# A change to a kernel

A Trainium2 kernel in raw Bass. Each change is traced through the code before it is run; then its result is given, and at the end why.

## The inputs

From the reference program:

~~~python
D_MODEL = 1024
BATCH = 1
SEQ = 512
DEPTH = 1
N_MEM = 256
POOL_WIDTH = D_MODEL
POOL_WINDOWS = (2, 4, 8, 16)
POOL_GROUPS = len(POOL_WINDOWS)
POOL_GROUP_DIM = POOL_WIDTH // POOL_GROUPS
LRU_WIDTH = D_MODEL
LRU_HEADS = 8
LRU_HEAD_DIM = LRU_WIDTH // LRU_HEADS
LRU_CONV = 4
LRU_C = 8.0
SCONV_WIDTH = D_MODEL
SCONV_K = 3
N_BRANCH = 3
SPLIT_POINTS = (POOL_WIDTH,
                POOL_WIDTH + LRU_WIDTH,
                POOL_WIDTH + LRU_WIDTH + SCONV_WIDTH,
                POOL_WIDTH + LRU_WIDTH + 2 * SCONV_WIDTH,
                POOL_WIDTH + LRU_WIDTH + 3 * SCONV_WIDTH)
IN_COLS = POOL_WIDTH + LRU_WIDTH + 3 * SCONV_WIDTH + N_BRANCH * D_MODEL
X_HEADS = 4
X_HEAD_DIM = D_MODEL // X_HEADS
D_FF = -(-8 * D_MODEL // (3 * 256)) * 256
ALPHA = (2 * DEPTH) ** 0.25
BETA = (8 * DEPTH) ** -0.25
LN_EPS = 1e-5
kernel_name = "hybrid_pool_rglru_shortconv_deepnorm"
~~~

The reference program's inputs, by name, type and shape:

~~~text
x: float32 [1, 512, 1024]
mem: float32 [1, 256, 1024]
w_in: float32 [1, 1024, 8192]
b_in: float32 [1, 8192]
pool_w: float32 [1, 4, 256, 256]
pool_scale: float32 [1, 1024]
lru_conv_w: float32 [1, 4, 1024]
lru_conv_b: float32 [1, 1024]
lru_w_r: float32 [1, 8, 128, 128]
lru_b_r: float32 [1, 1024]
lru_w_i: float32 [1, 8, 128, 128]
lru_b_i: float32 [1, 1024]
lru_lambda: float32 [1, 1024]
lru_w_out: float32 [1, 1024, 1024]
sconv_w: float32 [1, 3, 1024]
sconv_w_out: float32 [1, 1024, 1024]
w_mix_out: float32 [1, 1024, 1024]
xa_w_q: float32 [1, 1024, 1024]
xa_w_k: float32 [1, 1024, 1024]
xa_w_v: float32 [1, 1024, 1024]
xa_w_o: float32 [1, 1024, 1024]
ffn_w_gate: float32 [1, 1024, 2816]
ffn_w_up: float32 [1, 1024, 2816]
ffn_w_down: float32 [1, 2816, 1024]
ln_g: float32 [1, 3, 1024]
ln_b: float32 [1, 3, 1024]
~~~

## The kernel

This version passes the check below. Parts that the changes do not touch are left out, as marked.

~~~python
from contextlib import ExitStack
import concourse.bass as bass
from concourse import mybir
ALU = mybir.AluOpType
ACT = mybir.ActivationFunctionType
AX = mybir.AxisListType
F32 = mybir.dt.float32
F32R = mybir.dt.float32r
P = 128
# ... lines 10 to 15 stand in the diff
LRU_TAPS = 4
SCONV_TAPS = 3
TINY = 2.0 ** -100
(B_POOL, B_LRU, B_B, B_C, B_H, B_GATE0, B_GATE1, B_GATE2, POOL_SCALE, LRU_W0, LRU_W1, LRU_W2, LRU_W3,
 LRU_B, RATE_R_B, RATE_I_B, LAMBDA, SC_W0, SC_W1, SC_W2, DECAY, DECAY_EXP) = range(22)
class Signal:
    def __init__(self, sem, credit=0):
        self.sem, self.credit = sem, credit
    def done(self, n):
        return n + (1 + self.credit)
def hybrid_layer(nc, x, mem, w_in, b_in, pool_w, pool_scale, lru_conv_w, lru_conv_b, lru_w_r, lru_b_r,
                 lru_w_i, lru_b_i, lru_lambda, lru_w_out, sconv_w, sconv_w_out, w_mix_out, xa_w_q,
                 xa_w_k, xa_w_v, xa_w_o, ffn_w_gate, ffn_w_up, ffn_w_down, ln_g, ln_b, out):
    _, SEQ, D = x.shape
# ... lines 30 to 33 left out
    KT = D // P
# ... lines 35 to 37 left out
    HEADS = 4
    HD = D // HEADS
    SCORE_SCALE = float(HD) ** -0.5
    GROUPS = len(POOL_WINDOWS)
    COLS = 2048 // KT
    HALF = D // 2
    assert DEPTH == 1 and SEQ == 512 and COLS == 256 and HD == 256 and D == 1024
    A_BODY, G_BODY = 12, 4
    A_ITERS = GROUPS
    B_SET, B_SETS, B_OUTS = 7, 6, 16
    B_STEPS = 1 + B_SET * B_SETS + B_OUTS - 1
    F_FIRST, F_SET, F_SETS = 4, 7, (HT - 2) // 2
    F_STEPS = F_FIRST + F_SET * F_SETS
    HEAD_STEPS = 6
    A0 = 0
    B0 = A0 + A_BODY * A_ITERS
    C0 = B0 + B_STEPS
    D0 = C0 + KT
    E0 = D0 + HEAD_STEPS * HEADS
    F0 = E0 + KT
# ... lines 58 to 63 left out
    with ExitStack() as ctx:
        def sb(name, shape, dt=F32, where=ctx):
            return where.enter_context(nc.sbuf_tensor(name, shape, dt))
# ... lines 67 to 75 stand in the diff
        dev = sb("dev", [P, TT])
        eps = sb("eps", [P, 1])
        rstd = sb("rstd", [P, TT])
        row_max = sb("row_max", [P, TT])
# ... lines 80 to 86 stand in the diff
        with ExitStack() as scope:
            xq = sb("xq", [P, KT, SEQ], F32, scope)
        xT_h = sb("xT_h", [P, KT, SEQ], F32R)
# ... lines 90 to 97 stand in the diff
        act32 = sb("act32", [P, KT, SEQ])
        sb("past_xb", [P, 64])
# ... lines 100 to 122 left out
        with ExitStack() as scope:
            sb("to_rows", [P, 4 * TILES], F32, scope)
            rows = sb("rows", [P, 2, P], F32, scope)
            tok1 = sb("tok1", [P, POOL_PAD], F32, scope)
# ... lines 127 to 140 left out
            cnv_l = sb("cnv_l", [P, KT, SEQ], F32R, scope)
        with ExitStack() as scope:
# ... lines 143 to 148 stand in the diff
            sb("to_memT", [P, T_AT + 16 - 4 * TILES - MT * D], F32, scope)
            memT_h = sb("memT_h", [P, KT, M], F32R, scope)
# ... lines 151 to 155 left out
        st_h = sb("st_h", [P, SPLIT_SLOTS, SEQ], F32R)
        st_l = sb("st_l", [P, SPLIT_SLOTS, SEQ], F32R)
        gb = sb("gb", [P, 2, D])
        xnat = sb("xnat", [P, TT, D])
        with ExitStack() as scope:
            sb("to_xc", [P, 48], F32, scope)
            xc = sb("xc", [P, 2, 4, 256], F32R, scope)
# ... lines 163 to 170 stand in the diff
        qT_l = sb("qT_l", [P, 2, SEQ], F32R)
        probs = sb("probs", [P, TT, M])
        scaled = probs[:].rearrange("p t m -> p (t m)")
        with ExitStack() as scope:
            sb("to_x12", [P, 2 * SEQ + 1024 + 48], F32, scope)
# ... lines 176 to 184 stand in the diff
        rows_in_act = ctx.enter_context(nc.semaphore("rows_in_act"))
        first_in = ctx.enter_context(nc.semaphore("first_in"))
# ... lines 187 to 197 left out
        weights_used = signal("weights_used", SPLIT_SLOTS)
# ... lines 199 to 205 left out
        w_hi = signal("w_hi")
# ... lines 207 to 279 left out
        LOADS = {"A": (0, 0, 3, 2), "C": (12, 8, 0, 0), "D": (14, 10, 0, 0),
                 "E": (20, 16, 0, 0), "F": (22, 18, 0, 0), "G": (23, 19, 1, 1)}
        FIRST = {"A": A0, "B": B0, "C": C0, "D": D0, "E": E0, "F": F0, "G": G0}
        BODY = {"A": A_BODY, "B": 0, "C": 0, "D": 0, "E": 0, "F": 0, "G": G_BODY}
        def wait_raw(eng, phase, it, unit):
            per_body = BODY[phase] // 2
            if per_body and unit >= per_body:
                it, unit = it + 1, unit - per_body
            n = unit // 2 if not (phase == "A" and unit > S_UNIT) else (unit - unit % 2) // 2 - unit % 2
            before, each = LOADS[phase][unit % 2], LOADS[phase][2 + unit % 2]
            eng.wait_ge(raw_in[unit % 2], 16 * (it * each + (before + n + 1)))
        def step_no(phase, it, s):
            return it * BODY[phase] + (FIRST[phase] + s)
        def is_small(phase, s):
            return phase == "A" and s % A_BODY // 2 == S_UNIT
        def raw_part(phase, s):
            r, half = s // 2 % RAW_SLOTS, s % 2
            size = 512 if is_small(phase, s) else 1024
# ... lines 298 to 303 stand in the diff
        BT1, BT2 = (ta[:, 0], ta[:, 1]), (ta[:, 2], ta[:, 3])
        BT3, BT4 = (tb[:, 0], tb[:, 1]), (tb[:, 3], tb[:, 2])
        def quarter(n):
            return raw[:, n // 2, n % 2 * 1024:(n % 2 + 1) * 1024].rearrange("p (k n) -> p k n", k=4)
# ... lines 308 to 330 left out
        def b_step(s, product):
            if product == "P1":
                return 0 if s == 0 else 1 + B_SET * (s - 1) + 4
            return 1 + B_SET * s + "P5 P6 P2 P7 P1 P4 P3".split().index(product)
# ... lines 335 to 410 left out
        def param_rows():
            def tiles(w):
                return w.rearrange("o (t p) -> (o t) p", p=P)
            loads, at = [], 0
# ... lines 415 to 423 left out
        def _(sp):
            def load(phase, it, unit, *copies, sem=None):
                sp.wait_ge(w_lo.sem, w_lo.done(step_no(phase, it, 2 * unit - 3)))
                for dst, src in copies:
                    sp.dma_start(dst, src).then_inc(sem or raw_in[unit % 2], 16)
            def slot(unit):
# ... lines 430 to 434 left out
            for t in range(TT):
                sp.dma_start(act32[:].rearrange("p k s -> p (k s)")[:, t * D:(t + 1) * D],
                             x[0, t * P:(t + 1) * P, :]).then_inc(x_in[t], 16)
                if t == 1:
                    sp.dma_start(col_slot(0)[:, 0:KT // 2, :], cols(w_in, D)[:, 0:KT // 2, :]).then_inc(first_in, 16)
                if t == 2:
                    sp.dma_start(col_slot(0)[:, KT // 2:, :], cols(w_in, D)[:, KT // 2:, :]).then_inc(raw_in[0], 16)
# ... lines 442 to 463 left out
            def gate_load(dst, s, row, half, sem):
                src = cols(w_in, (5 + s // 2) * D + s % 2 * 2 * COLS + row * COLS)[:, 4 * half:4 * half + 4, :]
                sp.dma_start(dst, src).then_inc(sem, 16)
# ... lines 467 to 478 left out
            for s in range(1, B_SETS):
                sp.wait_ge(w_lo.sem, w_lo.done(B0 + b_step(s - 1, "P5")))
                sp.wait_ge(bs_sum.sem, bs_at(s - 1, 2))
                gate_load(b11(s), s, 0, 0, b11_in(s)[0])
                if s == 1:
                    sp.wait_ge(weights_used.sem, weights_used.done(B0 - 1))
                else:
                    sp.wait_ge(w_lo.sem, w_lo.done(B0 + b_step(s - 2, "P4")))
                gate_load(b22(s), s, 1, 1, b22_in(s)[0])
                sp.wait_ge(w_lo.sem, w_lo.done(B0 + b_step(s - 1, "P7")))
                gate_load(b21(s), s, 1, 0, b21_in(s)[0])
                sp.wait_ge(w_lo.sem, w_lo.done(B0 + b_step(s - 1, "P3")))
                gate_load(b12(s), s, 0, 1, b12_in(s)[0])
            sp.wait_ge(bs_sum.sem, bs_at(B_SETS - 1, 2))
            out_load(0)
            sp.wait_ge(w_lo.sem, w_lo.done(B0 + b_step(B_SETS - 1, "P7")))
            out_load(1)
            sp.wait_ge(bs_sum.sem, bs_at(B_SETS - 1, 4))
            out_load(2)
            sp.wait_ge(w_lo.sem, w_lo.done(B0 + b_step(B_SETS - 1, "P3")))
            out_load(3)
            for n in range(4, B_OUTS):
                before = [m for m in range(n) if out_quarter(m) == out_quarter(n)][-1]
                sp.wait_ge(w_lo.sem, w_lo.done(B0 + out_step_no(before)))
# ... lines 503 to 512 left out
            def block_load(dst, s, row, half, sem):
                w = (ffn_w_gate, ffn_w_up)[s % 2]
                src = cols(w, COLS + 2 * COLS * (s // 2) + COLS * row)[:, 4 * half:4 * half + 4, :]
                sp.dma_start(dst, src).then_inc(sem, 16)
# ... lines 517 to 528 left out
            for s in range(2, F_SETS):
                sp.wait_ge(s_sum.sem, s_at(s - 2, 4))
                sp.wait_ge(w_lo.sem, w_lo.done(F0 + f_step(s - 2, "P2")))
# ... lines 532 to 535 left out
                sp.wait_ge(w_lo.sem, w_lo.done(F0 + f_step(s - 1, "P1")))
# ... lines 537 to 541 left out
            sp.wait_ge(w_lo.sem, w_lo.done(F0 + f_step(F_SETS - 1, "P1")))
# ... lines 543 to 549 left out
            for t in range(TT):
                for n, part in enumerate((slice(0, HALF), slice(HALF, D)) if t == TT - 1 else (slice(0, D),)):
# ... lines 552 to 555 left out
        def _(pool):
# ... lines 557 to 559 left out
                                    pattern=[[-1, P]], channel_multiplier=1).then_inc(consts.sem, 1)
            nc.gpsimd.iota(tok1[:], pattern=[[1, POOL_PAD]], base=1, channel_multiplier=0,
                           allow_small_or_imprecise_dtypes=True).then_inc(consts.sem, 1)
# ... lines 563 to 572 stand in the diff
                for l in range(2):
                    j = i * 2 + l
# ... lines 575 to 577 left out
            pool.wait_ge(bc_sum.sem, bc_at(B_SETS - 1, "C12"))
            pool.dma_start(mem_nat[:], mem[0].rearrange("(t p) d -> p t d", p=P)).then_inc(mem_in, 16)
            pool.wait_ge(weights_used.sem, weights_used.done(C0 - 1))
            pool.wait_ge(out_add.sem, out_add.done(KT - 1))
            pool.dma_start(xnat[:], x[0].rearrange("(t p) d -> p t d", p=P)).then_inc(res_in, 16)
            def load_gb(n):
                pool.dma_start(gb[:, 0, :], ln_g[0, n:n + 1, :].broadcast_to([P, D])).then_inc(gb_in, 16)
                pool.dma_start(gb[:, 1, :], ln_b[0, n:n + 1, :].broadcast_to([P, D])).then_inc(gb_in, 16)
            load_gb(0)
            for n in POOL_STEPS:
                split("D", n)
            pool.wait_ge(ln_step.sem, ln_step.done(LN * TT - 1))
            load_gb(1)
            for n in POOL_STEPS:
                split("F", n)
# ... lines 593 to 596 left out
        def _(pe):
# ... lines 598 to 602 left out
                pe.wait_ge(w_lo.sem, w_lo.done(step_no(phase, it, s)))
            def col_unit(phase, it, unit, bank, mh, ml, width=SEQ, first=None):
# ... lines 605 to 611 stand in the diff
                                       h_[:, k, l * P:(l + 1) * P], l_[:, k, l * P:(l + 1) * P],
                                       mh[:, 4 * half + k, :], ml[:, 4 * half + k, :],
# ... lines 614 to 617 left out
            def turn(src, tile, bank, width=4):
                for half in range(2):
                    for n in range(width):
                        k = 4 * half + n
                        last = nc.tensor.transpose(ps[:, bank + half, n * P:(n + 1) * P],
                                                   src[:, tile, k * P:(k + 1) * P], ident[:])
# ... lines 624 to 637 left out
            def half_tokens(phase, unit, bank, part, between):
                tokens = slice(part * SEQ // 2, (part + 1) * SEQ // 2)
                for half in range(2):
# ... lines 641 to 647 stand in the diff
                            last = mm3(ps[:, bank + l, tokens],
                                       h_[:, k, l * P:(l + 1) * P], l_[:, k, l * P:(l + 1) * P],
# ... lines 650 to 654 left out
            def a_pass(i, first=False):
                j1 = i * 2 + 1
                if first:
                    pe.wait_ge(xt_lo.sem, xt_lo.done(3))
                    half_tokens("A", 0, 0, 0, {(0, 0): lambda: turn_x(TT - 1)})
# ... lines 660 to 677 left out
                h_, l_ = (w[:, 2, 0:512].rearrange("p (k n) -> p k n", k=2) for w in (wh, wl))
                for l in range(2):
                    for k in range(2):
                        last = mm3(ps[:, 6 + l, :], h_[:, k, l * P:(l + 1) * P], l_[:, k, l * P:(l + 1) * P],
                                   p_h[:, k, :], p_l[:, k, :], k == 0, k == 1)
                last.then_inc(weights_used.sem, 1)
                weights_ready("A", i, 7)
                pe.wait_ge(vr_lo.sem, vr_lo.done(j1))
                pe.wait_ge(u_full.sem, u_full.done(j1))
                for l in range(2):
                    for g in range(2):
                        at = (2 * g + l) * P
                        last = mm3(ps[:, 2 * l + g, :], wh[:, 3, at:at + P], wl[:, 3, at:at + P],
# ... lines 691 to 693 left out
                col_unit("A", i, 4, 4, xT_h, xT_l)
                pe.wait_ge(ypool.sem, ypool.done(j1))
                col_unit("A", i, 5, 6, xT_h, xT_l)
            a_pass(0, first=True)
            with pe.Fori(1, A_ITERS) as i:
# ... lines 699 to 705 stand in the diff
                        last = mm3(ps[:, bank, l * 256:(l + 1) * 256],
                                   h_[:, k, l * P:(l + 1) * P], l_[:, k, l * P:(l + 1) * P],
                                   mh[:, k, :], ml[:, k, :], fresh and l == 0 and k == 0, k == 3, shared=True)
                last.then_inc(weights_used.sem, 1)
            def gate_1(s):
                if s >= 2:
                    pe.wait_ge(gate_full.sem, gate_at(s - 2, "C21"))
                product("B", b_step(s, "P1"), ba_bank(s), x_part(0, 0), True)
            def out_half(c):
# ... lines 715 to 719 left out
                if c == 2:
                    pe.wait_ge(bc_sum.sem, bc_at(B_SETS - 2, "C11"))
                    pe.wait_ge(gate_full.sem, gate_at(B_SETS - 2, "C21"))
                if c == 4:
                    pe.wait_ge(bc_sum.sem, bc_at(B_SETS - 2, "C12"))
                    pe.wait_ge(gate_full.sem, gate_at(B_SETS - 1, "C21"))
                if c == 6:
                    pe.wait_ge(bc_sum.sem, bc_at(B_SETS - 1, "C12"))
                if c >= 8 and half == 0:
# ... lines 729 to 735 stand in the diff
                                   h_[:, k, l * P:(l + 1) * P], l_[:, k, l * P:(l + 1) * P],
                                   mh[:, 4 * half + k, :], ml[:, 4 * half + k, :],
# ... lines 738 to 741 left out
            for s in range(B_SETS):
# ... lines 743 to 748 left out
                product("B", b_step(s, "P5"), bd_bank(s), BT1, True)
# ... lines 750 to 776 left out
            def accumulate_half(phase, s, bank, t, half, start, stop):
                slot, w = s % SPLIT_SLOTS, ring(phase, s)
# ... lines 779 to 845 left out
            for h in range(HEADS):
# ... lines 847 to 853 left out
                col_unit("D", 0, 3 * h, 0, memT_h, memT_l, M)
# ... lines 855 to 859 left out
                for half in range(2):
                    s = 2 * (3 * h + 1) + half
# ... lines 862 to 868 stand in the diff
                            last = mm3(ps[:, 2 + m, 0:HD],
                                       memT_h[:, kk, m * P:(m + 1) * P], memT_l[:, kk, m * P:(m + 1) * P],
                                       h_[:, k, :], l_[:, k, :], kk == 0, kk == KT - 1)
# ... lines 872 to 877 left out
                col_unit("D", 0, 3 * h + 2, 4, xT_h, xT_l, first=q_first)
# ... lines 879 to 913 left out
            def first_group(unit, part, between):
                for half in range(2):
# ... lines 916 to 922 stand in the diff
                            last = mm3(ps[:, 2 + 2 * unit + l, part * 256:(part + 1) * 256],
                                       h_[:, k, l * P:(l + 1) * P], l_[:, k, l * P:(l + 1) * P],
# ... lines 925 to 998 left out
        def _(act):
            def split(phase, it, s):
                s += LOOKAHEAD
                act.wait_ge(weights_used.sem, weights_used.done(step_no(phase, it, s - SPLIT_SLOTS)))
                if is_small(phase, s):
                    act.wait_ge(small_in, 48 * (it + 1))
# ... lines 1005 to 1011 stand in the diff
                    nc.scalar.activation(dst[:, 4 * half:4 * half + 4, t * P:(t + 1) * P],
                                         ps[:, bank + half, :].rearrange("p (k q) -> p k q", k=4),
                                         ACT.Copy).then_inc(xt_hi.sem, 1)
            def turned_x(t, bank):
                for half in range(2):
                    act.wait_ge(xt_full.sem, xt_full.done(20 + 2 * t + half))
                    nc.scalar.activation(x_blocks[t // 2, half][0][:, :, t % 2 * P:(t % 2 + 1) * P],
                                         ps[:, bank + half, :].rearrange("p (k q) -> p k q", k=4),
                                         ACT.Copy).then_inc(xt_hi.sem, 1)
            def keep_x(t, bank):
                for half in range(2):
                    act.wait_ge(xt_lo.sem, xt_lo.done(20 + 2 * t + half))
                    nc.scalar.activation(xf[:, (X11, X21, X12, X22)[t // 2 * 2 + half], :, t % 2 * P:(t % 2 + 1) * P],
                                         ps[:, bank + half, :].rearrange("p (k q) -> p k q", k=4),
                                         ACT.Copy).then_inc(x_kept.sem, 1)
            def stage(source_ready, src, n, slot):
                source_ready()
                nc.scalar.activation(st_h[:, slot, :], src, ACT.Copy).then_inc(st_hi.sem, 1)
            def stage_c(k):
                stage(lambda: act.wait_ge(out_add.sem, out_add.done(KT + k)),
                      act32[:, k, :], k, k % SPLIT_SLOTS)
            def stage_e(k):
                stage(lambda: act.wait_ge(ot_full.sem, ot_full.done(k)), act32[:, k, :], k, k % SPLIT_SLOTS)
            def deviation(n, t, bank):
# ... lines 1036 to 1041 left out
                nc.scalar.activation(dev[:, t:t + 1], squares[:, t:t + 1], ACT.Sqrt, scale=1.0 / D,
# ... lines 1043 to 1045 left out
            for dst, src in param_rows()[:3]:
                act.dma_start(dst, src).then_inc(rows_in_act, 16)
            for t in range(TT):
# ... lines 1049 to 1058 stand in the diff
            def gate_chains(i):
                act.wait_ge(weights_used.sem, weights_used.done(step_no("A", i, 7)))
                act.wait_ge(lru_step.sem, lru_step.done(i * (2 * LRU) - 1))
                for l in range(2):
                    nc.scalar.activation(rt[l], ps[:, 2 * l, :], ACT.Sigmoid,
                                         bias=cur[:, RATE_R_B, l:l + 1]).then_inc(r_full.sem, 1)
                    nc.scalar.activation(ig[l], ps[:, 2 * l + 1, :], ACT.Sigmoid,
                                         bias=cur[:, RATE_I_B, l:l + 1]).then_inc(i_full.sem, 1)
                for l in range(2):
                    act.wait_ge(r_full.sem, r_full.done(i * 2 + l))
                    nc.scalar.activation(ae[l], rt[l], ACT.Exp,
                                         scale=cur[:, DECAY_EXP, l:l + 1]).then_inc(e_full.sem, 1)
                for l in range(2):
                    act.wait_ge(e_full.sem, e_full.done(i * 2 + l))
                    nc.scalar.activation(rt[l], rt[l], ACT.Tanh,
                                         scale=cur[:, DECAY, l:l + 1]).then_inc(t_full.sem, 1)
                for l in range(2):
                    act.wait_ge(lru_step.sem, lru_step.done(i * (2 * LRU) + l))
# ... lines 1077 to 1086 stand in the diff
                if product == "P1":
                    w_high("B", n, b11(s), b11_in(s))
                elif product == "P2":
                    w_high("B", n, b12(s), b12_in(s))
                elif product == "P4":
                    w_high("B", n, b22(s), b22_in(s))
                elif product == "P5":
                    w_high("B", n, bs1(s), (bs_sum.sem, bs_at(s, 1)))
                elif product == "P6":
                    w_high("B", n, b11(s), (bs_sum.sem, bs_at(s, 2)))
                elif product == "P7":
                    w_high("B", n, b21(s), (bs_sum.sem, bs_at(s, 3)))
                else:
                    w_high("B", n, b12(s), (bs_sum.sem, bs_at(s, 4)))
            def out_high(c):
                w_high("B", out_step_no(c), quarter(out_quarter(c)), out_in(c))
            def bt_high(n, dst, src):
                act.wait_ge(bt_sum.sem, bt_sum.done((2, 4, 7, 9)[n]))
                nc.scalar.activation(dst[0], tf[:, src], ACT.Copy).then_inc(bt_hi.sem, 1)
            def a_pass(i, last=False):
                for s in range(A_BODY):
                    if s and not (last and s >= A_BODY - LOOKAHEAD):
                        split("A", i, s)
                    if last and s == 8:
                        act.wait_ge(weights_used.sem, weights_used.done(step_no("A", i, 7)))
# ... lines 1112 to 1121 left out
                    if s in (2, 3):
# ... lines 1123 to 1126 left out
                        act.wait_ge(weights_used.sem, weights_used.done(step_no("A", i, 1)))
                        act.wait_ge(conv_step.sem, conv_step.done(j * CONV - 1))
                        nc.scalar.activation(zl[:, LRU_TAPS - 1:], ps[:, l, :], ACT.Identity,
                                             bias=cur[:, B_LRU, l:l + 1]).then_inc(zl_full.sem, 1)
                        act.wait_ge(zl_full.sem, zl_full.done(j))
                        act.wait_ge(iv_done.sem, iv_done.done(j - 2))
                        nc.scalar.activation(v[:, l, :], zl[:, 0:SEQ], ACT.Identity,
                                             scale=cur[:, LRU_W0, l:l + 1],
                                             bias=cur[:, LRU_B, l:l + 1]).then_inc(v_tap0.sem, 1)
                    if s in (3, 4):
                        j = i * 2 + (s - 3)
                        act.wait_ge(conv_step.sem, conv_step.done(j * CONV + 2))
                        nc.scalar.activation(vr_h[:, s - 3, :], v[:, s - 3, :], ACT.Copy).then_inc(vr_hi.sem, 1)
                    if s == 4:
                        act.wait_ge(weights_used.sem, weights_used.done(step_no("A", i, 3)))
                        for l in range(2):
                            j = i * 2 + l
                            act.wait_ge(pool_step.sem, pool_step.done(j * POOL - 4))
                            nc.scalar.activation(u[l][:, POOL_PAD:], ps[:, 2 + l, :], ACT.Identity,
                                                 bias=cur[:, B_POOL, l:l + 1]).then_inc(u_full.sem, 1)
                        for l in range(2):
                            j = i * 2 + l
                            act.wait_ge(pool_step.sem, pool_step.done(j * POOL + 2))
                            nc.scalar.activation(p_h[:, l, :], ws[l], ACT.Copy).then_inc(p_hi.sem, 1)
                    if s in (6, 7):
                        l = s - 6
                        j = i * 2 + l
                        act.wait_ge(weights_used.sem, weights_used.done(step_no("A", i, 5)))
                        act.wait_ge(sconv_step.sem, sconv_step.done(j * SCONV - 2 * SCONV))
                        nc.scalar.activation(c[:, l, :], ps[:, 4 + l, :], ACT.Identity,
                                             bias=cur[:, B_C, l:l + 1]).then_inc(c_full.sem, 1)
                    if s == 8:
                        gate_chains(i)
                    if s in (10, 11):
# ... lines 1161 to 1164 left out
                        nc.scalar.activation(o[:, l, :], ch[:, 0:SEQ], ACT.Identity,
                                             scale=cur[:, SC_W0, l:l + 1]).then_inc(o_tap0.sem, 1)
# ... lines 1167 to 1171 left out
            def keep_b(s, product, dst):
                act.wait_ge(weights_used.sem, b_used(s, product))
                nc.scalar.activation(dst[:], ps[:, ba_bank(s), :], ACT.Copy).then_inc(b_chain.sem, 1)
            def gate_sigmoid(s, row, tok, src):
                for l in range(2):
                    tile = 4 * (s % 2) + 2 * row + l
                    nc.scalar.activation(gate_c(s, row, tok)[:, l, :], src[:, l, :], ACT.Sigmoid,
                                         bias=par[:, B_GATE0 + s // 2, tile:tile + 1]).then_inc(gate_full.sem, 1)
# ... lines 1180 to 1192 left out
            def branch_high(branch, n):
                dst, src = ((lru_h, lru_f), (cnv_h, cnv_f))[branch]
                nc.scalar.activation(dst[:, 2 * n:2 * n + 2, :], src[:, 2 * n:2 * n + 2, :],
                                     ACT.Copy).then_inc(br_hi.sem, 1)
# ... lines 1197 to 1274 left out
            def probs_hi(h):
                for m in range(MT):
                    act.wait_ge(pT_full.sem, pT_full.done(MT * h + m))
                    nc.scalar.activation(pT_h[:, m, :], ps[:, 6 + m, :], ACT.Copy).then_inc(pT_hi.sem, 1)
            for h in range(HEADS):
                base = HEAD_STEPS * h
                for s in range(HEAD_STEPS):
                    if h or s > 2:
                        split("D", 0, base + s)
                    if s == 2:
                        act.wait_ge(weights_used.sem, weights_used.done(D0 + base + 1))
                        for d in range(2):
                            nc.scalar.activation(kT_h[:, d, :], ps[:, d, 0:M], ACT.Copy).then_inc(kT_hi.sem, 1)
# ... lines 1288 to 1292 left out
                    if s == 4:
                        act.wait_ge(weights_used.sem, weights_used.done(D0 + base + 3))
                        for m in range(MT):
                            nc.scalar.activation(v_h[:, h % 2, m, :], ps[:, 2 + m, 0:HD], ACT.Copy).then_inc(v_hi.sem, 1)
# ... lines 1297 to 1301 left out
                for d in range(2):
                    if d == 0:
                        act.wait_ge(q_first.sem, q_first.done(h))
                    else:
                        act.wait_ge(weights_used.sem, weights_used.done(D0 + base + 5))
                    nc.scalar.activation(qT_h[:, d, :], ps[:, 4 + d, :], ACT.Copy).then_inc(q_hi.sem, 1)
# ... lines 1308 to 1332 left out
            def t_high(n, dst, src):
                act.wait_ge(t_sum.sem, t_sum.done(n))
                nc.scalar.activation(dst[0], xf[:, src], ACT.Copy).then_inc(t_hi.sem, 1)
            def keep_chain(s, product, dst, bank):
                act.wait_ge(weights_used.sem, f_used(s, product))
                nc.scalar.activation(dst[:], ps[:, bank, :], ACT.Copy).then_inc(chain.sem, 1)
# ... lines 1339 to 1411 left out
            act.wait_ge(w_lo.sem, w_lo.done(F0 + f_step(final, "P3")))
            nc.scalar.activation(st_h[:, 0, :], hidden[:, 0, :], ACT.Copy).then_inc(st_hi.sem, 1)
            split("G", 0, -2)
            nc.scalar.activation(st_h[:, 1, :], hidden[:, 1, :], ACT.Copy).then_inc(st_hi.sem, 1)
            split("G", 0, -1)
            nc.scalar.activation(st_h[:, 2, :], hidden[:, 2, :], ACT.Copy).then_inc(st_hi.sem, 1)
            with act.Fori(0, G_ITERS) as i:
                for s in range(G_BODY):
                    split("G", i, s)
                    nc.scalar.activation(st_h[:, (s + LOOKAHEAD) % SPLIT_SLOTS, :],
                                         hidden[:, i * G_BODY + (s + LOOKAHEAD), :], ACT.Copy).then_inc(st_hi.sem, 1)
            for s in range(G_ITERS * G_BODY, HT - LOOKAHEAD):
                split("G", 0, s)
                nc.scalar.activation(st_h[:, (s + LOOKAHEAD) % SPLIT_SLOTS, :],
                                     hidden[:, s + LOOKAHEAD, :], ACT.Copy).then_inc(st_hi.sem, 1)
# ... lines 1427 to 1429 left out
        def _(dve):
            def split(phase, it, s):
# ... lines 1432 to 1439 stand in the diff
                    part = (slice(None), slice(4 * half, 4 * half + 4), slice(t * P, (t + 1) * P))
                    dve.wait_ge(xt_hi.sem, xt_hi.done(first + half))
# ... lines 1442 to 1449 left out
            def stage(src, n, slot):
                dve.wait_ge(st_hi.sem, st_hi.done(n))
                nc.vector.tensor_tensor(st_l[:, slot, :], src, st_h[:, slot, :].bitcast(F32),
                                        ALU.subtract).then_inc(st_lo.sem, 1)
            def layer_norm(n, t, bank, meanwhile=None):
# ... lines 1455 to 1458 left out
                else:
                    dve.wait_ge(weights_used.sem, weights_used.done((C0, E0)[n] + KT - 1))
# ... lines 1461 to 1490 left out
            for g, window in enumerate(POOL_WINDOWS):
                nc.vector.memset(inv_win[:, g:g + 1], 1.0 / window).then_inc(pads.sem, 1)
# ... lines 1493 to 1531 left out
            for l in range(2):
                nc.vector.memset(u[l][:, 0:POOL_PAD], 0.0).then_inc(pads.sem, 1)
            nc.vector.memset(zl[:, 0:LRU_TAPS - 1], 0.0).then_inc(pads.sem, 1)
            nc.vector.memset(ch[:, 0:SCONV_TAPS - 1], 0.0).then_inc(pads.sem, 1)
            dve.wait_ge(pads.sem, pads.done(4 + GROUPS))
            dve.wait_ge(corr_step.sem, corr_step.done(GROUPS))
# ... lines 1538 to 1550 left out
            def pool_tile(i, l, lag_at):
                j = i * 2 + l
                dve.wait_ge(pads.sem, pads.done(4 + GROUPS))
# ... lines 1554 to 1597 left out
            def sconv(i, l):
                j = i * 2 + l
                dve.wait_ge(weights_used.sem, weights_used.done(step_no("A", i, 9)))
                dve.wait_ge(c_full.sem, c_full.done(j))
                dve.wait_ge(sconv_step.sem, sconv_step.done(j * SCONV - 1))
                nc.vector.scalar_tensor_tensor(out=ch[:, SCONV_TAPS - 1:], in0=ps[:, 4 + l, :],
                                               scalar=cur[:, B_H, l:l + 1], in1=c[:, l, :], op0=ALU.add,
                                               op1=ALU.mult).then_inc(sconv_step.sem, 1)
                dve.wait_ge(o_tap0.sem, o_tap0.done(j))
                for k in range(1, SCONV_TAPS):
                    if k > 1:
                        dve.wait_ge(sconv_step.sem, sconv_step.done(j * SCONV + (k - 1)))
                    nc.vector.scalar_tensor_tensor(out=o[:, l, :], in0=ch[:, k:k + SEQ],
                                                   scalar=cur[:, SC_W0 + k, l:l + 1], in1=o[:, l, :],
                                                   op0=ALU.mult, op1=ALU.add).then_inc(sconv_step.sem, 1)
            def conv_out(i, l):
                j = i * 2 + l
                if l == 0:
                    dve.wait_ge(weights_used.sem, weights_used.done(step_no("A", i, 11)))
                dve.wait_ge(sconv_step.sem, sconv_step.done(j * SCONV + 2))
                nc.vector.scalar_tensor_tensor(out=cnv_f[:, bass.ds(j, 1), :].rearrange("p k s -> p (k s)"),
# ... lines 1619 to 1628 stand in the diff
                                                "P4": b22}[product](s))
            def out_low(c):
                w_low("B", out_step_no(c), quarter(out_quarter(c)))
            def gate_sum_1(s):
                if s:
                    dve.wait_ge(bs_sum.sem, bs_at(s - 1, 4))
                    dve.wait_ge(w_lo.sem, w_lo.done(B0 + b_step(s - 1, "P6")))
# ... lines 1636 to 1642 left out
            def gate_sum_2(s):
                dve.wait_ge(bs_sum.sem, bs_at(s, 3))
                dve.wait_ge(w_lo.sem, w_lo.done(B0 + b_step(s, "P1")))
                nc.vector.tensor_tensor(b11(s), bs1(s), b11(s), ALU.subtract).then_inc(bs_sum.sem, 1)
            def gate_sum_4(s):
                dve.wait_ge(bs_sum.sem, bs_at(s, 2))
                dve.wait_ge(w_lo.sem, w_lo.done(B0 + b_step(s, "P2")))
# ... lines 1650 to 1674 left out
            def bt_low(n, dst, src):
                dve.wait_ge(bt_hi.sem, bt_hi.done(n))
                nc.vector.tensor_tensor(dst[1], tf[:, src], dst[0].bitcast(F32), ALU.subtract).then_inc(bt_lo.sem, 1)
            split("A", 0, 0)
            def a_pass(i, lag_at, last=False):
# ... lines 1680 to 1683 left out
                for s in range(A_BODY):
# ... lines 1685 to 1719 left out
                    if s == 7:
                        for l in range(2):
                            if l == 0:
                                dve.wait_ge(weights_used.sem, weights_used.done(step_no("A", i, 6)))
                            nc.vector.tensor_scalar(
                                act32[:, bass.ds(i * 2 + l, 1), :].rearrange("p k s -> p (k s)"),
                                ps[:, 6 + l, :], cur[:, POOL_SCALE, l:l + 1], None, ALU.mult).then_inc(ypool.sem, 1)
# ... lines 1727 to 1745 left out
            def gate_11(s):
# ... lines 1747 to 1752 left out
                dve.wait_ge(weights_used.sem, b_used(s, "P2"))
# ... lines 1754 to 1761 left out
            def gate_12(s):
                dve.wait_ge(weights_used.sem, b_used(s, "P3"))
# ... lines 1764 to 1782 left out
            def branch_low(branch, n):
                h_, l_, f_ = (b[:, 2 * n:2 * n + 2, :] for b in ((lru_h, lru_l, lru_f), (cnv_h, cnv_l, cnv_f))[branch])
                dve.wait_ge(br_hi.sem, br_hi.done(4 * branch + n))
                nc.vector.tensor_tensor(l_, f_, h_.bitcast(F32), ALU.subtract).then_inc(br_lo.sem, 1)
# ... lines 1787 to 1891 left out
            for h in range(HEADS):
                base = HEAD_STEPS * h
                for s in range(HEAD_STEPS):
                    if h or s > 2:
                        split("D", 0, base + s)
                    if s == 2:
# ... lines 1898 to 1901 left out
                        if h == 0:
                            turned(16, 2, 4, xT_h, xT_l)
                            dve.wait_ge(w_lo.sem, w_lo.done(D0 + POOL_STEPS[-1]))
# ... lines 1905 to 1941 left out
            def next_low(s, product):
                src = {"P1": a11, "P2": a12, "P4": a22}
# ... lines 1944 to 1947 left out
            def t_low(n, dst, src):
                dve.wait_ge(t_hi.sem, t_hi.done(n))
                nc.vector.tensor_tensor(dst[1], xf[:, src], dst[0].bitcast(F32), ALU.subtract).then_inc(t_lo.sem, 1)
# ... lines 1951 to 1969 left out
            def c_11(s):
                gated_free(s, "C11")
                dve.wait_ge(weights_used.sem, f_used(s, "P2"))
# ... lines 1973 to 1981 left out
            def c_12(s):
                gated_free(s, "C12")
                dve.wait_ge(weights_used.sem, f_used(s, "P3"))
# ... lines 1985 to 2092 left out
~~~

## The check

Each version is built for the chip and then run in the instruction-level simulator with its race detector on. The run must end, and the outputs must be finite and agree with the reference within bounds. A version can fail by a data race, a semaphore race, a deadlock, NaN or inf, wrong values, a read of memory that it has not written, or a refusal by the build. The simulator fills memory that was never written with NaN and refuses most reads of bytes that still belong to an earlier tile.

## Change 1, to the kernel above

~~~diff
--- before.py
+++ after.py
@@ -10,6 +10,8 @@
 SPLIT_SLOTS = 4
 RAW_SLOTS = 2
 LOOKAHEAD = SPLIT_SLOTS - 1
+W_SPARE = 64
+SMALL_PAD = 16
 LN_EPS = 1e-5
 POOL_WINDOWS = (2, 4, 8, 16)
 POOL_PAD = max(POOL_WINDOWS)
@@ -67,9 +69,6 @@
         def signal(name, credit=0):
             return Signal(ctx.enter_context(nc.semaphore(name)), credit)
         ident = sb("ident", [P, P])
-        par = sb("par", [P, DECAY_EXP + 1, KT])
-        corr = sb("corr", [P, GROUPS, POOL_PAD])
-        inv_win = sb("inv_win", [P, GROUPS])
         sums = sb("sums", [P, TT, 2])
         neg_mean = sb("neg_mean", [P, TT])
         squares = sb("squares", [P, TT])
@@ -80,7 +79,7 @@
         neg_max = sb("neg_max", [P, TT])
         row_sum = sb("row_sum", [P, TT])
         inv_sum = sb("inv_sum", [P, TT])
-        sb("to_2k", [P, 20])
+        sb("to_1k", [P, SMALL_PAD])
         with ExitStack() as scope:
             sb("to_xa", [P, 48], F32, scope)
             xa = sb("xa", [P, 8, 4, 256], F32R, scope)
@@ -90,8 +89,8 @@
         xT_l = sb("xT_l", [P, KT, SEQ], F32R)
         sb("past_xa", [P, 64])
         raw = sb("raw", [P, RAW_SLOTS, 2048])
-        wh = sb("wh", [P, SPLIT_SLOTS, 1024], F32R)
-        wl = sb("wl", [P, SPLIT_SLOTS, 1024], F32R)
+        wh = sb("wh", [P, SPLIT_SLOTS, 1024 + W_SPARE], F32R)
+        wl = sb("wl", [P, SPLIT_SLOTS, 1024 + W_SPARE], F32R)
         with ExitStack() as scope:
             sb("to_xb", [P, 48], F32, scope)
             xb = sb("xb", [P, 4, 4, 256], F32R, scope)
@@ -143,6 +142,11 @@
             sb("to_lru_h", [P, T_AT + 16], F32, scope)
             lru_h = sb("lru_h", [P, KT, SEQ], F32R, scope)
             cnv_h = sb("cnv_h", [P, KT, SEQ], F32R, scope)
+            par = sb("par", [P, DECAY_EXP + 1, KT], F32, scope)
+            corr = sb("corr", [P, GROUPS, POOL_PAD], F32, scope)
+            inv_win = sb("inv_win", [P, GROUPS], F32, scope)
+            cur = sb("cur", [P, DECAY_EXP + 1, 2], F32, scope)
+            soft = sb("soft", [P, 8, KT], F32, scope)
         with ExitStack() as scope:
             sb("to_mem", [P, 4 * TILES], F32, scope)
             mem_nat = sb("mem_nat", [P, MT, D], F32, scope)
@@ -163,8 +167,10 @@
             sb("past_xc", [P, 16], F32, scope)
             p1, q_sum, r_sum = (sb(name, [P, SEQ], F32, scope) for name in ("p1", "q_sum", "r_sum"))
             gated = sb("gated", [P, 4, SEQ], F32, scope)
+        sb("to_kT", [P, 48])
         kT_h = sb("kT_h", [P, 2, M], F32R)
         kT_l = sb("kT_l", [P, 2, M], F32R)
+        sb("past_kT", [P, 16])
         v_h = sb("v_h", [P, 2, MT, HD], F32R)
         v_l = sb("v_l", [P, 2, MT, HD], F32R)
         qT_h = sb("qT_h", [P, 2, SEQ], F32R)
@@ -176,9 +182,6 @@
             x12 = sb("x12", [P, 2, 4, 256], F32R, scope)
             xf = sb("xf", [P, 5, 4, 256], F32, scope)
         hidden = sb("hidden", [P, HT, SEQ])
-        sb("past_ig", [P, 32])
-        cur = sb("cur", [P, DECAY_EXP + 1, 2])
-        soft = sb("soft", [P, 8, KT])
         ps = ctx.enter_context(nc.psum_tensor("ps", [P, 8, 512], F32))
         x_in = [ctx.enter_context(nc.semaphore(f"x_in{t}")) for t in range(TT)]
         rows_in = ctx.enter_context(nc.semaphore("rows_in"))
@@ -298,6 +301,18 @@
             return raw[:, r, half * size:(half + 1) * size], size
         def ring(phase, s):
             return (FIRST[phase] + s) % SPLIT_SLOTS
+        def w_at(phase, s):
+            if phase == "A":
+                return 16 if s < 2 else 0
+            n = FIRST[phase] + s
+            if B0 <= n < C0:
+                return 16 if n - B0 in [b_step(m, name) for m in range(B_SETS) for name in ("P1", "P2", "P3")] else 0
+            if D0 <= n < E0:
+                return (16, 48, 0)[(n - D0) // 2 % 3]
+            return 0
+        def w_slot(w, phase, s, size=1024):
+            at = w_at(phase, s)
+            return w[:, ring(phase, s), at:at + size]
         def x_part(row, tok):
             return tuple(b[:, 4 * row:4 * row + 4, tok * 256:(tok + 1) * 256] for b in (xT_h, xT_l))
         TF1, TF2, TF4, TF3 = range(4)
@@ -563,10 +578,10 @@
             for dst, src in param_rows()[3:]:
                 pool.dma_start(dst, src).then_inc(rows_in, 16)
             def split(phase, s):
-                n, slot = FIRST[phase] + s, ring(phase, s)
+                n = FIRST[phase] + s
                 pool.wait_ge(w_hi.sem, w_hi.done(n))
                 pool.wait_ge(w_lo.sem, w_lo.done(n - 1))
-                nc.gpsimd.tensor_tensor(wl[:, slot, :], raw_part(phase, s)[0], wh[:, slot, :].bitcast(F32),
+                nc.gpsimd.tensor_tensor(w_slot(wl, phase, s), raw_part(phase, s)[0], w_slot(wh, phase, s).bitcast(F32),
                                         ALU.subtract).then_inc(w_lo.sem, 1)
             pool.sem_inc(iv_done.sem, iv_done.credit)
             with pool.Fori(0, A_ITERS) as i:
@@ -605,7 +620,7 @@
                 for half in range(2):
                     s = 2 * unit + half
                     weights_ready(phase, it, s)
-                    h_, l_ = (w[:, ring(phase, s), :].rearrange("p (k n) -> p k n", k=4) for w in (wh, wl))
+                    h_, l_ = (w_slot(w, phase, s + BODY[phase]).rearrange("p (k n) -> p k n", k=4) for w in (wh, wl))
                     for l in range(2):
                         for k in range(4):
                             last = mm3(ps[:, bank + l, 0:width],
@@ -641,7 +656,7 @@
                     s = 2 * unit + half
                     if part == 0:
                         weights_ready(phase, 0, s)
-                    h_, l_ = (w[:, s, :].rearrange("p (k n) -> p k n", k=4) for w in (wh, wl))
+                    h_, l_ = (w_slot(w, "A", s).rearrange("p (k n) -> p k n", k=4) for w in (wh, wl))
                     for l in range(2):
                         for k in range(4):
                             kk = 4 * half + k
@@ -699,7 +714,7 @@
                 a_pass(i)
             def product(phase, n, bank, x_part_, fresh):
                 weights_ready(phase, 0, n)
-                h_, l_ = (w[:, ring(phase, n), :].rearrange("p (k n) -> p k n", k=4) for w in (wh, wl))
+                h_, l_ = (w_slot(w, phase, n).rearrange("p (k n) -> p k n", k=4) for w in (wh, wl))
                 mh, ml = x_part_
                 for l in range(2):
                     for k in range(4):
@@ -729,7 +744,7 @@
                     pe.wait_ge(out_mul.sem, out_mul.done(2 * (0, 3, 1, 2)[u - 4] + 1))
                 n = out_step_no(c)
                 weights_ready("B", 0, n)
-                h_, l_ = (w[:, ring("B", n), :].rearrange("p (k n) -> p k n", k=4) for w in (wh, wl))
+                h_, l_ = (w_slot(w, "B", n).rearrange("p (k n) -> p k n", k=4) for w in (wh, wl))
                 for l in range(2):
                     for k in range(4):
                         last = mm3(ps[:, out_banks(u)[l], :],
@@ -862,7 +877,7 @@
                     if h == 0 and half == 1:
                         turn_next("C", 3)
                     weights_ready("D", 0, s)
-                    h_, l_ = (w[:, ring("D", s), :].rearrange("p (k n) -> p k n", k=4) for w in (wh, wl))
+                    h_, l_ = (w_slot(w, "D", s).rearrange("p (k n) -> p k n", k=4) for w in (wh, wl))
                     for m in range(MT):
                         for k in range(4):
                             kk = 4 * half + k
@@ -916,7 +931,7 @@
                     s = 2 * unit + half
                     if part == 0:
                         weights_ready("F", 0, s)
-                    h_, l_ = (w[:, ring("F", s), :].rearrange("p (k n) -> p k n", k=4) for w in (wh, wl))
+                    h_, l_ = (w_slot(w, "F", s).rearrange("p (k n) -> p k n", k=4) for w in (wh, wl))
                     mh, ml = x_blocks[part, half]
                     for l in range(2):
                         for k in range(4):
@@ -1005,7 +1020,7 @@
                 elif s % 2 == 0:
                     wait_raw(act, phase, it, s // 2)
                 src, size = raw_part(phase, s)
-                nc.scalar.activation(wh[:, ring(phase, s), 0:size], src, ACT.Copy).then_inc(w_hi.sem, 1)
+                nc.scalar.activation(w_slot(wh, phase, s, size), src, ACT.Copy).then_inc(w_hi.sem, 1)
             def turned(first, t, bank, dst, width):
                 for half in range(2):
                     act.wait_ge(xt_full.sem, xt_full.done(first + half))
@@ -1049,10 +1064,10 @@
                 turned(2 * t, t, 2 * t, xT_h, P)
                 if t == 1:
                     act.wait_ge(first_in, 16)
-                    nc.scalar.activation(wh[:, 0, :], raw[:, 0, 0:1024], ACT.Copy).then_inc(w_hi.sem, 1)
+                    nc.scalar.activation(w_slot(wh, "A", 0), raw[:, 0, 0:1024], ACT.Copy).then_inc(w_hi.sem, 1)
                 if t == 2:
                     wait_raw(act, "A", 0, 0)
-                    nc.scalar.activation(wh[:, 1, :], raw[:, 0, 1024:2048], ACT.Copy).then_inc(w_hi.sem, 1)
+                    nc.scalar.activation(w_slot(wh, "A", 1), raw[:, 0, 1024:2048], ACT.Copy).then_inc(w_hi.sem, 1)
             split("A", 0, -1)
             act.wait_ge(soft_step.sem, soft_step.done(1))
             nc.scalar.activation(soft[:, 2, :], soft[:, 1, :], ACT.Exp).then_inc(soft_exp.sem, 1)
@@ -1077,10 +1092,9 @@
                     nc.scalar.activation(sq[l], sq[l], ACT.Sqrt).then_inc(sq_full.sem, 1)
             split("A", 0, 0)
             def w_high(phase, n, src, ready):
-                slot = ring(phase, n)
                 act.wait_ge(weights_used.sem, weights_used.done(FIRST[phase] + n - SPLIT_SLOTS))
                 act.wait_ge(*ready)
-                nc.scalar.activation(wh[:, slot, :].rearrange("p (k n) -> p k n", k=4), src,
+                nc.scalar.activation(w_slot(wh, phase, n).rearrange("p (k n) -> p k n", k=4), src,
                                      ACT.Copy).then_inc(w_hi.sem, 1)
             def gate_high(s, product):
                 n = b_step(s, product)
@@ -1432,8 +1446,7 @@
                 s += LOOKAHEAD
                 dve.wait_ge(w_hi.sem, w_hi.done(step_no(phase, it, s)))
                 src, size = raw_part(phase, s)
-                slot = ring(phase, s)
-                nc.vector.tensor_tensor(wl[:, slot, 0:size], src, wh[:, slot, 0:size].bitcast(F32),
+                nc.vector.tensor_tensor(w_slot(wl, phase, s, size), src, w_slot(wh, phase, s, size).bitcast(F32),
                                         ALU.subtract).then_inc(w_lo.sem, 1)
             def turned(first, t, bank, dst_h, dst):
                 for half in range(2):
@@ -1619,10 +1632,9 @@
                                                in0=ps[:, 6 + l, :], scalar=cur[:, B_B, l:l + 1],
                                                in1=o[:, l, :], op0=ALU.add, op1=ALU.mult).then_inc(out_step.sem, 1)
             def w_low(phase, n, src):
-                slot = ring(phase, n)
                 dve.wait_ge(w_hi.sem, w_hi.done(FIRST[phase] + n))
-                nc.vector.tensor_tensor(wl[:, slot, :].rearrange("p (k n) -> p k n", k=4), src,
-                                        wh[:, slot, :].rearrange("p (k n) -> p k n", k=4).bitcast(F32),
+                nc.vector.tensor_tensor(w_slot(wl, phase, n).rearrange("p (k n) -> p k n", k=4), src,
+                                        w_slot(wh, phase, n).rearrange("p (k n) -> p k n", k=4).bitcast(F32),
                                         ALU.subtract).then_inc(w_lo.sem, 1)
             def gate_low(s, product):
                 w_low("B", b_step(s, product), {"P1": b11, "P6": b11, "P5": bs1, "P2": b12, "P3": b12, "P7": b21,
~~~

### Trace

1. The hunks, in order.
 - Constants `W_SPARE = 64` and `SMALL_PAD = 16`.
 - `par`, `corr` and `inv_win` leave the permanent area, and `to_2k` (20 words) becomes `to_1k` (16 words).
 - Each slot of `wh` and `wl` grows from 1024 to 1088 words.
 - `par`, `corr`, `inv_win`, `cur` and `soft` go into the scope of `lru_h` and `cnv_h`.
 - `to_kT` (48) and `past_kT` (16) are added around `kT_h` and `kT_l`.
 - `past_ig`, `cur` and `soft` behind `hidden` are deleted.
 - New helpers `w_at` and `w_slot`.
 - Pool `split`, PE `col_unit`, `half_tokens`, `product`, `out_half`, the D value loop and `first_group`, ACT `split`, the two first copies and `w_high`, and DVE `split` and `w_low` now go through `w_slot`.
 - No semaphore, wait, increment or PSUM bank changes.

2. Bounds of `w_slot`. The offsets are 0, 16 and 48. The largest slice is 48 + 1024 = 1072, which is at most 1088. The slice stays in one slot and has 1024 contiguous words, so `rearrange("p (k n) -> p k n", k=4)` still gives 4 by 256. For small units the size is 512. Slots remain disjoint rows. An offset of 16 words is 64 bytes, so fp32 element alignment holds. No operand changes engine or memory space.

3. Phase A, first trip. Do writer and reader agree on steps 0 and 1? ACT writes `w_slot(wh, "A", 0)` and `w_slot(wh, "A", 1)`, so both are at 16. The first pass reads unit 0 through `half_tokens("A", 0, ...)`, with s = 0, 1 and `w_slot(w, "A", s)`, also 16. `split("A", 0, -1)` writes s = 2 at offset 0. The DVE split with raised s equal to 0 or 1 would give 16 as well, but its first calls are in left-out lines. The printed `split("A", 0, 0)` writes s = 3 at 0.

4. Phase A, later trips. ACT `split("A", i, 9)` raises s to 12, and `12 < 2` is false, so slot 0 is written at offset 0. The next trip reads unit 0 with `w_slot(w, phase, s + BODY[phase])`, which is s = 12, ring 0, offset 0. Step 13 behaves the same. For a middle unit, s = 4 is written at 0 and read as 16, ring 0, offset 0. In the first pass `col_unit` units 4 and 5 read steps 8 to 11 as 20 to 23, all at 0. The mismatch that s = 0 and s = 12 suggest is therefore removed by the added `BODY[phase]`.

5. The small unit of A. `raw_part` gives 512 words, and `w[:, 2, 0:512]` and `wh[:, 3, at:at + P]` read from zero. Those are steps 6 and 7, and `w_at("A", 6)` is 0. They agree.

6. Phase B. `w_high`, `w_low` and `product` all pass the same n. The P1 steps are 0, 5, 12, 19, 26, 33; P2 of set 0 is 3 and P3 of set 0 is 7, so these use 16. P5 at step 1, P6 at 2, P7 at 4 and P4 at 6 use 0. Output steps use the same function in `out_high`, `out_low` and `out_half`. `w_at` calls `b_step`, which is defined further down but before the bodies run. They agree on every step.

7. Phase boundaries. ACT and DVE `split` may write three steps of the next phase. Outside A, `w_at` works on the absolute n. `split("D", 0, 23)` has s = 26, n = D0 + 26 = E0 + 2, so offset 0, as an E reader obtains. A split from C that crosses to D0 + 2 gives `(16, 48, 0)[1]` = 48, and a D reader at s = 2 gives 48 too. A crossing out of A would miss this rule, but `last and s >= A_BODY - LOOKAHEAD` stops it, and B is written by `w_high`.

8. Phase D and the Pool split. Unit 3h reads at 16, the value unit 3h+1 at 48 and unit 3h+2 at 0. Pool's `split` uses s without lookahead, and calls `w_slot` for `wl` and `wh` with that same s. Its whole 1024 words match `raw_part`'s size outside A. F, C, E and G give 0, and G's `s + 4` keeps ring and offset. `accumulate_half` keeps `w = ring(phase, s)` with its slice left out. Phases C, E and G need base 0, which an unshifted slice supplies.

9. Ordering on the slots. Can a new offset let a write overtake a read? ACT still waits on `weights_used` four steps back before writing a slot, DVE still waits on `w_hi`, and PE on `w_lo`. Shifted ranges are within the slot those waits already guard. No new overlap arises.

10. Space in bytes. Small tensors appear padded to 8 words: old 128+176+64+8+8+72+24 = 480, new 128+8+72+16 = 224. The names `to_2k` and `to_1k` imply 32 words in front, giving 512 and 256. From 256: xT 8192, past_xa 64, raw 4096, wh and wl 8704, act32 4096 and past_xb 64 bring the base of the scopes to 25472.
 Above it: st 4096, gb 2048, xnat 4096, kT with pads 1088, v 2048, qT 2048, probs 1024, hidden 11264, in all 27712. The end is 53184 words, 212736 bytes. The Trainium skill's SBUF page gives about 208 KiB usable, so about 200 bytes remain. Lines 100 to 122 are left out, and any permanent tensor there would break this sum.

11. The moved parameters. `par` starts at base + T_AT + 16 + 8192, and the group ends 360 words later, at base + T_AT + 8568. Do other live tensors share those bytes? Of the printed permanent tensors, st, xnat, kT, v, qT, probs and hidden are written for C and later. `par` is last named in `gate_sigmoid` of B; `cur`, `corr` and `inv_win` serve A, and `soft` its start.
 `mem_nat` loads after the last `bc_sum` "C12" and lies at 4 * TILES, well below. `memT_h` begins at T_AT + 16, and 2048 words end below `par`.

12. The remaining neighbours are the working tensors of A and B in the other scopes (`u`, `v`, `ig`, `ta`, `tb`, `tf`, `cnv_l` among them). T_AT and lines 127 to 140 are left out, so disjointness cannot be computed. `ta` and `tb` come to 8192 words, the same as `lru_h` plus `cnv_h`, which fits `par` being placed behind them. `ig` ended below `past_ig`'s end, at about 27744. No printed line shows a collision; none excludes one.

13. First writers under the new names. The names and writers are unchanged: transposed rows for `par`, memset for `inv_win`, ACT and DVE for `soft`. A tensor in a closed scope is used like `lru_h` and `tok1`, later in the blocks. Early reads such as `soft[:, 1, :]` keep their `soft_step` wait.

14. Weighing. Every offset agrees between writer and reader, including the riskiest, A's wrap from step 0 to step 12, closed by `s + BODY[phase]`. Space is tight but fits on the printed lines. The residual risk is an overlap of `par` or `cur` with a working buffer of A or B, which would be a race or a refused read. The forecast is a pass.

Verdict before the run: it passes the check (chance of passing: 72 in 100).

### Result

The version passed the check.

## Why change 1 passed

A near version read memory that it had not written, or went out of bounds:

~~~text
RuntimeError: Attempt to read data for sbuf tensor wh (id: 25) accessed memory that's partially uninitialized
~~~

From that version to this one:

~~~diff
--- before.py
+++ after.py
@@ -305,9 +305,9 @@
             if phase == "A":
                 return 16 if s < 2 else 0
-            if phase == "B":
-                return 16 if s in [b_step(n, name) for n in range(B_SETS) for name in ("P1", "P2", "P3")
-                                   if s < 1 + B_SET * (B_SETS - 1) + 4 or name == "P3"] else 0
-            if phase == "D":
-                return (16, 48, 0)[s // 2 % 3]
+            n = FIRST[phase] + s
+            if B0 <= n < C0:
+                return 16 if n - B0 in [b_step(m, name) for m in range(B_SETS) for name in ("P1", "P2", "P3")] else 0
+            if D0 <= n < E0:
+                return (16, 48, 0)[(n - D0) // 2 % 3]
             return 0
         def w_slot(w, phase, s, size=1024):
~~~

The easiest place to break is a split that crosses a phase. ACT and DVE `split` do `s += LOOKAHEAD`, so a phase that calls them through its last three steps (D's loop does; C's calls are left out) writes the first three of the next under the old phase's name, while PE reads under the new name. `n = FIRST[phase] + s` with `if D0 <= n < E0:` makes the offset depend on the absolute step. A C writer with raised s = KT + 2 gets n = D0 + 2 and offset 48, as the reader `w_slot(w, "D", s)` does at s = 2.

The near version tested `phase == "D"`, so a C writer got 0. D0 = 48 + 58 + 8 = 114, so D0 + 2 = 116 is slot 0. A reader at 48 covers words 48 to 1071, but earlier writes reach word 1039 at most (offset 16). Words 1040 to 1071 were never written, which fits "partially uninitialized" on `wh`. The message names no pair; the Pool read of `wh` in `split("D", 2)` is the likely one. The near B rule gave the same set: its extra test, s < 40, excludes no P1 or P2 step (largest 33 and 38).

D into E had the mirror fault: s = 24 to 26 at 16, 16, 48, read at 0. Those words were initialized, so shifted and stale values would follow (not run). The rule comes from the code and the printed message.

On a chip. No chip run of this version is shown, and a pass in the simulator leaves that open.

The trace in hindsight. The forecast was right. Step 7 decided it: it traced C into D0 + 2 and D into E0 + 2, the crossings that the near version got wrong. Step 14 instead called A's wrap the riskiest, though steps 4 and 7 close both.

Step 12 is false in "at about 27744": the old layout had no kT pads (64 words), so `past_ig` ended at 27712 - 64 + 32 = 27680 words above the scope base. Its sizes for `ta` and `tb`, and `ig` ending there, are guesses, since those shapes are left out.

Steps 10 to 12 rested on left-out lines. The pass settles that the build finds space and that the moved `par`, `cur`, `corr`, `inv_win` and `soft` met no clash that the checker reports in this run.

To carry over. When a ring slot gains a step-dependent offset, compute it from the absolute step where a split can cross a phase boundary, and compare writer and reader for every lookahead step that crosses a phase boundary or wraps a loop body.
